# A change to a kernel

A Trainium2 kernel in Tile. Each change is traced through the code before it is run; then its result is given, and at the end why.

## The inputs

From the reference program:

~~~python
D_MODEL = 1024
BATCH = 1
SEQ = 256
DEPTH = 2
N_MIXERS = 2
N_ATTN_LAYERS = (DEPTH + 1) // 2
N_SSD_LAYERS = DEPTH // 2
MEM_LEN = 256
EPS = 1e-6
DA_HEAD_DIM = 64
DA_N_HEADS = D_MODEL // (2 * DA_HEAD_DIM)
DA_QK_WIDTH = DA_N_HEADS * 2 * DA_HEAD_DIM
DA_V_WIDTH = DA_N_HEADS * 2 * DA_HEAD_DIM
DA_IN_WIDTH = 2 * DA_QK_WIDTH + DA_V_WIDTH
Q_BLOCK = 128
ROPE_THETA = 10000.0
SSD_EXPAND = 2
SSD_D_INNER = SSD_EXPAND * D_MODEL
SSD_HEAD_DIM = 64
SSD_N_HEADS = SSD_D_INNER // SSD_HEAD_DIM
SSD_N_GROUPS = 8
SSD_HEADS_PER_GROUP = SSD_N_HEADS // SSD_N_GROUPS
SSD_D_STATE = 128
SSD_CONV_WIDTH = 4
SSD_CONV_DIM = SSD_D_INNER + 2 * SSD_N_GROUPS * SSD_D_STATE
SSD_IN_WIDTH = SSD_D_INNER + SSD_CONV_DIM + SSD_N_HEADS
SSD_CHUNK = 128
XA_N_HEADS = 4
XA_HEAD_DIM = D_MODEL // XA_N_HEADS
FFN_HIDDEN = 2816
kernel_name = "hybrid_diffattn_mamba2_macaron_memxattn"
~~~

The reference program's inputs, by name, type and shape:

~~~text
x: float32 [1, 256, 1024]
mem: float32 [1, 256, 1024]
positions: int32 [1, 256]
ffn1_norm: float32 [2, 1024]
ffn1_w_gate: float32 [2, 1024, 2816]
ffn1_w_up: float32 [2, 1024, 2816]
ffn1_w_down: float32 [2, 2816, 1024]
mix_norm: float32 [2, 1024]
da_w_in: float32 [1, 1024, 3072]
da_lambda_q1: float32 [1, 64]
da_lambda_k1: float32 [1, 64]
da_lambda_q2: float32 [1, 64]
da_lambda_k2: float32 [1, 64]
da_subln: float32 [1, 128]
da_w_out: float32 [1, 1024, 1024]
ssd_w_in: float32 [1, 1024, 6176]
ssd_conv_w: float32 [1, 4, 4096]
ssd_conv_b: float32 [1, 4096]
ssd_dt_bias: float32 [1, 32]
ssd_A_log: float32 [1, 32]
ssd_D: float32 [1, 32]
ssd_gnorm: float32 [1, 2048]
ssd_w_out: float32 [1, 2048, 1024]
xa_norm: float32 [2, 1024]
xa_mem_norm: float32 [2, 1024]
xa_w_q: float32 [2, 1024, 1024]
xa_w_kv: float32 [2, 1024, 2048]
xa_w_o: float32 [2, 1024, 1024]
ffn2_norm: float32 [2, 1024]
ffn2_w_gate: float32 [2, 1024, 2816]
ffn2_w_up: float32 [2, 1024, 2816]
ffn2_w_down: float32 [2, 2816, 1024]
final_norm: float32 [1024]
~~~

## The kernel

This version passes the check below. Parts that the changes do not touch are left out, as marked.

~~~python
from contextlib import ExitStack
import concourse.bass as bass
import concourse.tile as tile
from concourse import mybir
from concourse._compat import with_exitstack
F32 = mybir.dt.float32
F32R = mybir.dt.float32r
BF16 = mybir.dt.bfloat16
I32 = mybir.dt.int32
AF = mybir.ActivationFunctionType
ALU = mybir.AluOpType
AX = mybir.AxisListType
# ... lines 13 to 25 left out
    import math
    if v == 0.0:
        return 0.0
    m, e = math.frexp(v)
    return math.ldexp(round(m * 4096.0), e - 12)
def _pieces(step):
    from fractions import Fraction
    pi2 = Fraction(6283185307179586476925286766559005768394338798750211641949889184615632812572417997256069650684234135964296173026564613294187689219101164463450718816256962234900568205403877042211119289245897909860763928857621951331866892256951296467573566330542403818291297133846920697220908653296426787214521, 10**(len("6283185307179586476925286766559005768394338798750211641949889184615632812572417997256069650684234135964296173026564613294187689219101164463450718816256962234900568205403877042211119289245897909860763928857621951331866892256951296467573566330542403818291297133846920697220908653296426787214521") - 1))
    t = Fraction(step) / pi2
    t -= round(t)
    out = []
    for _ in range(3):
        c = Fraction(_b12(float(t)))
        out.append(float(c / Fraction(step)))
        t -= c
    return out
@with_exitstack
def trunk(ctx, tc, a, out):
    nc = tc.nc
    const = ctx.enter_context(tc.tile_pool(name="const", bufs=1))
    wp = ctx.enter_context(tc.tile_pool(name="wp", bufs=9))
    hp = ctx.enter_context(tc.tile_pool(name="hp", bufs=4))
    xp = ctx.enter_context(tc.tile_pool(name="xp", bufs=8))
    sp = ctx.enter_context(tc.tile_pool(name="sp", bufs=28))
    wk = ctx.enter_context(tc.tile_pool(name="wk", bufs=7))
    sm = ctx.enter_context(tc.tile_pool(name="sm", bufs=3))
    pacc = ctx.enter_context(tc.tile_pool(name="pacc", bufs=8, space=bass.MemoryType.PSUM))
    dram = ctx.enter_context(tc.tile_pool(name="dram", bufs=1, space=bass.MemoryType.DRAM))
    def slot(name, dt=F32):
        return sp.tile([P, 512], dt, name=name, tag="s")
    def acc(name):
        return pacc.tile([P, 512], F32, name=name, tag="acc")
    def small_ps(name):
        return pacc.tile([P, 512], F32, name=name, tag="acc")
    def work(name, n=512, dt=F32):
        return wk.tile([P, n], dt, name=name, tag="v", bufs=6) if n <= 256 else wk.tile([P, n], dt, name=name, tag="w")
    ident = const.tile([P, P], F32, name="ident")
    nc.scalar.dma_start(ident, a["cst"][:, C_ID:C_ID + P])
    rows0 = const.tile([KT + 1, P], F32, name="rows0")
    nc.scalar.dma_start(rows0, a["rows0"])
    h = [[const.tile([P, 512], F32, name=f"h{t}{c}") for c in range(2)] for t in range(2)]
    def load_x(c):
        for t in range(2):
            nc.sync.dma_start(h[t][c], a["x"][0, t * P:(t + 1) * P, c * 512:(c + 1) * 512])
    load_x(0)
    warm = slot("warm")
    nc.vector.memset(warm, 0.0)
    cst = const.tile([P, C_W - P], F32, name="cst")
    triu = cst[:, C_TRIU - P:C_TRIU]
    neghalf = const.tile([P, 16], F32, name="neghalf")
    nc.gpsimd.memset(neghalf, -0.5)
    class Pipe:
        def __init__(self):
            self.t = 0.0
            self.q = []
        def after(self, us, f):
            self.q.append((self.t + us, f))
        def pe(self, us):
            self.t += us
            while True:
                due = [e for e in self.q if e[0] <= self.t]
                if not due:
                    return
                self.run(min(due, key=lambda e: e[0]))
        def when(self, us, cond, f):
            self.after(us, lambda: f() if cond() else self.when(0.6, cond, f))
        def run(self, e):
            self.q.remove(e)
            e[1]()
        def need(self, lst, i):
            while i >= len(lst) or lst[i] is None:
                e = min(self.q, key=lambda e: e[0])
                self.t = max(self.t, e[0])
                self.run(e)
            return lst[i]
    pipe = Pipe()
    units = []
    written = []
    class W:
        def __init__(self, src, k0, nk, c0, n):
            self.src, self.k0, self.nk, self.c0, self.n = src, k0, nk, c0, n
            self.t = None
        def load(self, k=None, nk=None):
            if k is None:
                if self.t is not None:
                    return
                k, nk = 0, self.nk
            if self.t is None:
                t = wp.tile([P, 2048], F32, name="w", tag="w")
                self.t = t[:, :self.nk * self.n].rearrange("p (k c) -> p k c", c=self.n)
            r0 = (self.k0 + k) * P
            nc.sync.dma_start(self.t[:, k:k + nk, :], self.src[r0:r0 + nk * P, self.c0:self.c0 + self.n]
                              .rearrange("(k p) c -> p k c", p=P))
    class Pair:
        def __init__(self, parts, k0):
            self.parts, self.k0 = parts, k0
            self.t = None
        def load(self):
            if self.t is not None:
                return
            self.t = wp.tile([P, 2048], F32, name="w", tag="w").rearrange("p (k c) -> p k c", c=512)
            o = 0
            for src, c0, n in self.parts:
                nc.sync.dma_start(self.t[:, :, o:o + n], src[self.k0 * P:(self.k0 + 4) * P, c0:c0 + n]
                                  .rearrange("(k p) c -> p k c", p=P))
                o += n
    class Sum:
        def __init__(self, l, r, into=None):
            self.l, self.r, self.into, self.k0 = l, r, into, 0
            self.t = None
        def load(self):
            if self.t is not None:
                return
            self.l.load()
            if self.into is None:
                self.r.load()
                self.t = wp.tile([P, 2048], F32, name="w", tag="w").rearrange("p (k c) -> p k c", c=512)
            else:
                self.t = self.l.t
            w = self.r
            if self.into == "dma":
                for k in (0, 2):
                    r0 = (w.k0 + k) * P
                    nc.gpsimd.dma_start(self.t[:, k:k + 2, :], w.src[r0:r0 + 2 * P, w.c0:w.c0 + w.n]
# ... lines 150 to 156 stand in the diff
            self.hi = None
        def split(self):
            if self.hi is not None:
                return
            hi = hp.tile([P, 1024], F32R, name="whi", tag="hi")
            lo = hp.tile([P, 1024], F32R, name="wlo", tag="lo")
            ncol = sum(n for _, _, n in self.parts)
            self.hi, self.lo = (t[:, :self.nk * ncol].rearrange("p (k c) -> p k c", c=ncol) for t in (hi, lo))
            o = 0
            for w, c0, n in self.parts:
                w.load()
                src = w.t[:, self.k0 - w.k0:self.k0 - w.k0 + self.nk, c0:c0 + n]
                hv = self.hi[:, :, o:o + n]
                nc.scalar.copy(hv, src)
                self.eng.tensor_tensor(self.lo[:, :, o:o + n], src, hv.bitcast(F32), op=ALU.subtract)
                o += n
    grans = []
    done = [0]
    def ready(n):
        while done[0] < min(len(grans), n):
            grans[done[0]].split()
            done[0] += 1
    def use(gr):
        for g in gr:
            ready(g.at + AHEAD + 1)
            yield g
    def run_units():
        for gs, _ in units:
            for g in gs:
                g.at = len(grans)
                grans.append(g)
        E = mybir.EngineType
        with tc.manual_schedule(engines={E.PE, E.DVE, E.Activation, E.SP}):
            begin(first_norm)
            for gs, f in units[:2]:
                f(*gs)
        for gs, f in units[2:written[0]]:
            f(*gs)
        with tc.manual_schedule(engines={E.PE}):
            for gs, f in units[written[0]:written[1]]:
                f(*gs)
        for gs, f in units[written[1]:]:
            f(*gs)
    def mm3(o, lh, ll, rh, rl, start, stop, onto=False):
        nc.tensor.matmul(o, lhsT=lh, rhs=rh, start=start, stop=False, skip_group_check=onto)
        nc.tensor.matmul(o, lhsT=lh, rhs=rl, start=False, stop=False, skip_group_check=onto)
        nc.tensor.matmul(o, lhsT=ll, rhs=rh, start=False, stop=stop, skip_group_check=onto)
    def proj(kind, src, c0, ncol, norm, name, fins, eng=None):
        nk = 2048 // ncol
        ws = [W(src, k, nk, c0, ncol) for k in range(0, KT, nk)]
        for i, fin in enumerate(fins):
            def run(*gr, fin=fin):
                ps = v2(acc(name))
                for g in use(gr):
                    for k in range(g.nk):
                        kt = g.k0 + k
                        xh, xl = pipe.need(norm.x, kt)
                        for j in range(2):
                            js = slice(j * P, (j + 1) * P)
                            flags = (kt == 0 and j == 0, kt == KT - 1 and j == 1)
                            if kind == "a":
                                mm3(ps[:, j, :], g.hi[:, k, js], g.lo[:, k, js], xh, xl, *flags)
                            else:
                                mm3(ps[:, j, :], xh[:, js], xl[:, js], g.hi[:, k, :], g.lo[:, k, :], *flags)
                        pipe.pe(0.72)
                fin(ps)
            units.append(([Gran(k, 4, (ws[k // nk], 256 * i, 256), eng=eng if k and not i else None) for k in (0, 4)], run))
    def columns(src, c0, norm, name, fins):
        ws = [W(src, k, 4, c0, 512) for k in (0, 4)]
        out = []
        for i, fin in enumerate(fins):
            box = []
            for k0 in (0, 4):
                def step(g, fin=fin, box=box):
                    if not box:
                        box.append(v2(acc(name)))
                    for k in range(g.nk):
                        kt = g.k0 + k
                        xh, xl = pipe.need(norm.x, kt)
                        for j in range(2):
                            js = slice(j * P, (j + 1) * P)
                            mm3(box[0][:, j, :], g.hi[:, k, js], g.lo[:, k, js], xh, xl,
                                kt == 0 and j == 0, kt == KT - 1 and j == 1)
                        pipe.pe(0.72)
                    if g.k0:
                        fin(box[0])
                out.append((Gran(k0, 4, (ws[k0 // 4], 256 * i, 256)), step))
        return out
    def wide(parts, norm, name, fin, eng=None, single=False):
        ws = [[W(src, k, 4, c0, n) for k in range(0, KT, 4)] for src, c0, n in parts]
        def run(*gr):
            ps = [acc(name) for _ in range(2)]
            for g in use(gr):
                for k in range(g.nk):
                    kt = g.k0 + k
                    xh, xl = pipe.need(norm.x, kt)
                    if single and kt < 4:
                        for i, (l, r) in enumerate(((xh, g.hi), (xl, g.hi), (xh, g.lo))):
                            for t in range(2):
                                nc.tensor.matmul(ps[t], lhsT=l[:, t * P:(t + 1) * P], rhs=r[:, k, :],
                                                 start=kt == 0 and i == 0, stop=False)
                        pipe.pe(1.36)
                        continue
                    for t in range(2):
                        ts = slice(t * P, (t + 1) * P)
                        mm3(ps[t], xh[:, ts], xl[:, ts], g.hi[:, k, :], g.lo[:, k, :], kt == 0, kt == KT - 1)
                        pipe.pe(0.68)
            fin(ps)
        cut = [(k, 1) for k in range(KT)] if single else ((0, 2), (2, 2), (4, 2), (6, 2))
        units.append(([Gran(k, nk, *((w[k // 4], 0, n) for w, (_, _, n) in zip(ws, parts)),
                            eng=eng if k in ((3, 5) if single else (6,)) else None) for k, nk in cut], run))
    def stream(parts, norm, name, fin):
        ws = [Pair(parts, k) for k in range(0, KT, 4)]
        ps = []
        def step(g):
            if not ps:
                ps.extend(acc(name) for _ in range(2))
            for k in range(g.nk):
                kt = g.k0 + k
                xh, xl = pipe.need(norm.x, kt)
                for t in range(2):
                    ts = slice(t * P, (t + 1) * P)
                    mm3(ps[t], xh[:, ts], xl[:, ts], g.hi[:, k, :], g.lo[:, k, :], kt == 0, kt == KT - 1)
                    pipe.pe(0.68)
            if kt == KT - 1:
# ... lines 282 to 294 stand in the diff
        def s(i):
            return lambda k: tuple(v[:, k * P:(k + 1) * P] for v in pipe.need(mix, i))
        plan = [(x1, s(0)), (b11, a(0, 0)), (b22, s(1)), (x2, s(2)), (b21, a(0, 1)), (x3, s(3)), (x4, a(1, 1))]
        out = []
        for i in order:
            w, lhs = plan[i]
            for k0 in (0, 2):
                def step(g, i=i, lhs=lhs, k0=k0):
                    if not k0:
                        banks[i] = banks[ONTO[i]] if i in ONTO else acc("seven")
                    for k in range(k0, k0 + 2):
                        lh, ll = lhs(k)
                        mm3(banks[i], lh, ll, g.hi[:, k - k0, :], g.lo[:, k - k0, :], k == 0 and i < 2, k == 3, onto=i in ONTO)
                        pipe.pe(0.68)
                    if k0:
                        for w in {0: (x2, x3), 3: (x4,)}.get(i, ()):
                            w.load()
                        after(i, banks)
                out.append((Gran(w.k0 + k0, 2, (w, 0, 512)), step))
        return out
    def share(hosts, s, counts):
        out, hosts = [], list(hosts)
        for i, n in enumerate(counts):
            out += hosts[:n] + s[2 * i:2 * i + 2]
            hosts = hosts[n:]
        return out + hosts
    def weave(steps):
        def run(*gr):
            for g, (_, f) in zip(use(gr), steps):
                f(g)
        units.append(([g for g, _ in steps], run))
    def down(src, half, ks, lhs, banks, first, last):
        def step(g):
            if not banks:
                banks.extend(acc("out") for _ in range(2))
            for k in range(g.nk):
                kt = g.k0 + k
                for t in range(2):
                    xh, xl = pipe.need(lhs, kt)
                    ts = slice(t * P, (t + 1) * P)
                    mm3(banks[t], xh[:, ts], xl[:, ts], g.hi[:, k, :], g.lo[:, k, :], kt == first, kt == end)
                    pipe.pe(0.68)
                if kt == end:
                    last(half, banks)
        end = ks[-1][0] + ks[-1][1] - 1 if last else -1
        return [(Gran(k, 2, (w, 0, 512)), step) for w in [W(src, k0, nk, half * 512, 512) for k0, nk in ks]
                for k in range(w.k0, w.k0 + w.nk, 2)]
    def out_b(src, nkt, lhs, fin, order, hooks={}):
        banks = [[], []]
        first, last = order[0], order[-1] + 3
        def run(*gr, half):
            if not banks[half]:
                banks[half] += [acc("out") for _ in range(2)]
            for g in use(gr):
                for k in range(g.nk):
                    kt = g.k0 + k
                    for t in range(2):
                        xh, xl = pipe.need(lhs, kt)
                        ts = slice(t * P, (t + 1) * P)
                        mm3(banks[half][t], xh[:, ts], xl[:, ts], g.hi[:, k, :], g.lo[:, k, :], kt == first, kt == last)
                        pipe.pe(0.68)
                    if kt == last:
                        fin(half, banks[half])
        for half, k0 in [(c, k) for k in order for c in range(2)]:
            if (half, k0) in hooks:
                units.append(([], hooks[half, k0]))
            w = W(src, k0, 4, half * 512, 512)
            for k in range(k0, k0 + 4, 2):
                units.append(([Gran(k, 2, (w, 0, 512))], lambda *gr, half=half: run(*gr, half=half)))
    def split_act(dst_hi, dst_lo, src, scale):
        if not isinstance(src, (list, tuple)):
            dst_hi, dst_lo, src, scale = [dst_hi], [dst_lo], [src], [scale]
        for h_, s_, c_ in zip(dst_hi, src, scale):
            nc.scalar.activation(h_, s_, AF.Copy, scale=c_)
        for h_, l_, s_, c_ in zip(dst_hi, dst_lo, src, scale):
            nc.vector.scalar_tensor_tensor(l_, s_, c_, h_.bitcast(F32), op0=ALU.mult, op1=ALU.subtract)
    def rpow(src, scale, n, name, eps=EPS):
        m = sm.tile([P, 16], F32, name="msq", tag="msq")
        nc.vector.tensor_scalar(m[:, :n], src, scale, eps, op0=ALU.mult, op1=ALU.add)
        c = sm.tile([P, 16], F32, name=name, tag=name)
        nc.gpsimd.tensor_tensor(c[:, :n], m[:, :n], neghalf[:, :n], op=ALU.pow)
        return c
    def combine(y, out, waits, pre=()):
# ... lines 378 to 380 left out
        def mix(i, l, r, op):
# ... lines 382 to 391 left out
        steps = [*pre, lambda: mix(0, part(1, 0), part(1, 1), ALU.subtract), lambda: cut(0),
                 lambda: mix(2, 0, part(0, 0), ALU.subtract), lambda: mix(1, 2, part(0, 1), ALU.add), lambda: cut(1),
                 lambda: cut(2), lambda: mix(3, part(0, 0), part(1, 0), ALU.subtract), lambda: cut(3)]
        for f, w in zip(steps, waits):
            pipe.after(w, f)
    class Norm:
# ... lines 398 to 407 left out
        def square(self, c):
# ... lines 409 to 412 left out
            if self.n == 2:
                s = sm.tile([P, 16], F32, name="nsum", tag="nsum")
                nc.vector.tensor_tensor(s[:, 0:2], self.ss[:, 0:2], self.ss[:, 2:4], op=ALU.add)
# ... lines 416 to 431 left out
        def put(self, k, *pss):
# ... lines 433 to 435 left out
            if self.mixes:
                if units and self is not first_norm:
# ... lines 438 to 443 left out
        def blocks(self):
# ... lines 445 to 448 left out
            def full(p):
                for j in range(2):
                    xh, xl = self.x[2 * p + j]
                    nc.vector.tensor_tensor(v2(self.y[p])[:, j, :], xh.bitcast(F32), xl.bitcast(F32), op=ALU.add)
# ... lines 453 to 457 left out
        def add(self, c):
# ... lines 459 to 465 left out
    def upd(scale, norm):
        def fin(c, ps):
            for t in range(2):
                if scale == 1.0:
                    nc.vector.tensor_tensor(h[t][c], ps[t], h[t][c], op=ALU.add)
                else:
                    nc.vector.scalar_tensor_tensor(h[t][c], ps[t], scale, h[t][c], op0=ALU.mult, op1=ALU.add)
            norm.add(c)
        return fin
    cols0 = const.tile([P, KT + 1], F32, name="cols0")
    def begin(norm):
# ... lines 477 to 506 left out
        def second():
# ... lines 508 to 512 left out
        pipe.after(2.7, second)
# ... lines 514 to 516 left out
    first_norm = nrm = Norm(cols0, mixes=True)
# ... lines 518 to 560 left out
    def mem_prep():
# ... lines 562 to 566 left out
        nc.vector.tensor_tensor(mss[:, 4:6], mss[:, 0:2], mss[:, 2:4], op=ALU.add)
        nc.vector.tensor_scalar(mcol[:, 2:4], mss[:, 4:6], 1.0 / D, EPS, op0=ALU.mult, op1=ALU.add)
# ... lines 569 to 586 left out
    def lam_col():
# ... lines 588 to 590 left out
        nc.vector.tensor_reduce(lam[:, 0:2], pr, axis=AX.X, op=ALU.add)
# ... lines 592 to 597 left out
    def rope_tables():
# ... lines 599 to 610 left out
        for step in (2.0 ** 19, 2.0 ** 7, 2.0 ** -5):
            big = 1.5 * 2.0 ** 23 * step
            part = work("part", S)
            v.tensor_scalar(part, rest, big, big, op0=ALU.add, op1=ALU.subtract)
# ... lines 615 to 621 left out
            v.tensor_scalar(k, f, 12582912.0, 12582912.0, op0=ALU.add, op1=ALU.subtract)
            v.tensor_tensor(f, f, k, op=ALU.subtract)
            v.scalar_tensor_tensor(f, part, c2, f, op0=ALU.mult, op1=ALU.add)
            if first:
                v.scalar_tensor_tensor(tot, part, c3, f, op0=ALU.mult, op1=ALU.add)
                first = False
            else:
                v.scalar_tensor_tensor(f, part, c3, f, op0=ALU.mult, op1=ALU.add)
                v.tensor_tensor(tot, tot, f, op=ALU.add)
        v.scalar_tensor_tensor(tot, rest, 1.0 / TWO_PI, tot, op0=ALU.mult, op1=ALU.add)
        k = work("whole2", S)
        v.tensor_scalar(k, tot, 12582912.0, 12582912.0, op0=ALU.add, op1=ALU.subtract)
# ... lines 634 to 636 left out
        v.tensor_scalar(neg, neg, -1.0, 0.25, op0=ALU.mult, op1=ALU.add)
# ... lines 638 to 641 left out
    def ffn_hidden(nm, l, norm, fin, tail, extra=None):
# ... lines 643 to 650 left out
        def gate_fin(c):
            def fin(ps):
                if c == 0:
                    pipe.after(T["gate"], gated(c, ps, 512))
                else:
                    gated(c, ps, 512)()
            return fin
        def up_fin(c, o=0, n=512):
            def fin(ps):
                if o:
                    gated(c, ps, n)()
                us = box.pop(c)
                for t in range(2):
                    nc.vector.scalar_tensor_tensor(us[t][:, :n], ps[t][:, o:o + n], norm.col[:, t:t + 1], us[t][:, :n],
                                                   op0=ALU.mult, op1=ALU.mult)
                pipe.after(T["hid"], lambda: turn(c, us, n))
                extras(c)
            return fin
        def extras(c):
            for i in (2 * c, 2 * c + 1):
                if extra and i in extra:
                    extra[i]()
        def seven_fin(c):
            us, t = {}, {}
            def after(i, b):
                v = nc.vector
                def copy():
                    t[i] = work(f"p{i}")
                    nc.scalar.copy(t[i], b[i])
                def c12():
                    us[0] = t[3]
                    v.tensor_tensor(us[0], b[2], t[3], op=ALU.subtract)
                    nc.scalar.copy(b[2], t[1])
                    nc.scalar.activation(us[0], us[0], AF.Silu, scale=norm.col[:, 0:1])
                def c22():
                    us[1] = t[0]
                    v.tensor_tensor(t[0], t[0], b[5], op=ALU.subtract)
                    nc.scalar.activation(t[0], t[0], AF.Silu, scale=norm.col[:, 1:2])
                    if c == 4:
                        extras(6)
                def up(r):
                    v.scalar_tensor_tensor(us[r], b[i], norm.col[:, r:r + 1], us[r], op0=ALU.mult, op1=ALU.mult)
                    if r:
                        pipe.after(T["hid"], lambda: turn(c, [us[0], us[1]], 512))
                        extras(c)
                pipe.after(0.7, {0: copy, 1: copy, 3: copy, 2: c12, 5: c22, 4: lambda: up(0), 6: lambda: up(1)}[i])
            return after
        def turn(c, us, n):
            for i in range(0, n // P, 2):
                tp = v2(small_ps("htp"))
                for j in range(2):
                    for t in range(2):
                        nc.tensor.transpose(tp[:, j, t * P:(t + 1) * P], us[t][:, (i + j) * P:(i + j + 1) * P], ident)
                hi = v2(slot("hid_hi", F32R))
                lo = v2(slot("hid_lo", F32R))
                nc.scalar.copy(hi, tp)
                nc.vector.tensor_tensor(lo, tp, hi.bitcast(F32), op=ALU.subtract)
                for j in range(2):
                    hid[4 * c + i + j] = (hi[:, j, :], lo[:, j, :])
        wg, wu = a[nm + "_w_gate"][l], a[nm + "_w_up"][l]
        wide([(wg, 0, 512)], norm, "gate", gate_fin(0), **({} if units else dict(single=True, eng=nc.gpsimd)))
        c = HID // 512
        half = stream([(wg, c * 512, 256), (wu, c * 512, 256)], norm, "gateup", up_fin(c, 256, 256))
        five, six = [0, 1, 1, 1, 1, 0, 1], [1, 1, 1, 1, 1, 0, 1]
        if norm is first_norm:
            wide([(wu, 0, 512)], norm, "up", up_fin(0))
            n = half + stream([(wg, 512, 512)], norm, "gate", gate_fin(1)) + stream([(wu, 512, 512)], norm, "up", up_fin(1))
            counts = {2: [5, 1, 1, 1, 1, 1, 1], 3: [1, 1, 2, 1, 1, 1, 1], 4: [1, 1, 1, 1, 1, 1, 1]}
        else:
            n = stream([(wu, 0, 512)], norm, "up", up_fin(0)) + half
            counts = {1: six, 2: five, 3: six, 4: five}
        wd = a[nm + "_w_down"][l]
        def part(half, ps):
            def go():
                for t in range(2):
                    nc.vector.scalar_tensor_tensor(h[t][half], ps[t], 0.5, h[t][half], op0=ALU.mult, op1=ALU.add)
            pipe.after(0.7, go)
        d0 = down(wd, 0, [(0, 4), (20, 2), (4, 4), (8, 4), (12, 4), (16, 4)], hid, [], 0, fin)
        d1 = down(wd, 1, [(0, 4), (20, 2), (4, 4), (8, 4)], hid, [], 0, part)
        for i, j in ((0, 2), (2, 3), (3, 5), (5, 7)):
# ... lines 731 to 737 stand in the diff
        tail = tail(hid, wd)
        weave(steps + d0[7:9] + tail[:1] + d0[9:] + tail[1:])
    def ffn(nm, l, norm, nxt, extra=None):
        fin = upd(0.5, nxt)
        ffn_hidden(nm, l, norm, fin, lambda hid, wd: down(wd, 1, [(12, 4), (16, 4)], hid, [], 12, fin), extra)
    def diff_attention(norm, nxt, kv):
        w_in = a["da_w_in"][0]
        tab = {}
        qk = {}
        ats = {}
        ot = [None] * 8
        held = []
        def tables():
            t = const.tile([P, 6, 32], F32, name="cossinr")
            for i in range(2):
                nc.vector.tensor_scalar(t[:, i, :], cos[:, i, :], norm.col[:, i:i + 1], None, op0=ALU.mult)
                nc.vector.tensor_scalar(t[:, 2 + i, :], sin[:, i, :], norm.col[:, i:i + 1], None, op0=ALU.mult)
            nc.vector.tensor_scalar(t[:, 4:6, :], t[:, 2:4, :], -1.0, None, op0=ALU.mult)
            tab["t"] = t
        def rope(ps, key):
            b4 = [P, 8, 2, 32]
            r = "p (h x f) -> p h x f"
            rot = []
            for t in range(2):
                c, s, n = (tab["t"][:, i + t, :] for i in (0, 2, 4))
                x = ps[t].rearrange(r, x=2, f=32)
                t1, t2 = slot("rt1"), slot("rt2")
                nc.vector.tensor_tensor(t1.rearrange(r, x=2, f=32), x, c.unsqueeze(1).unsqueeze(1).broadcast_to(b4), op=ALU.mult)
                o = t2.rearrange(r, x=2, f=32)
                b3 = [P, 8, 32]
                nc.vector.tensor_tensor(o[:, :, 0, :], x[:, :, 1, :], n.unsqueeze(1).broadcast_to(b3), op=ALU.mult)
                nc.vector.tensor_tensor(o[:, :, 1, :], x[:, :, 0, :], s.unsqueeze(1).broadcast_to(b3), op=ALU.mult)
                nc.gpsimd.tensor_tensor(t1, t1, t2, op=ALU.add)
                rot.append(t1)
            def turn():
                for i in range(2):
                    tp = v2(small_ps("qkt"))
                    for j in range(2):
                        for t in range(2):
                            f = (2 * i + j) * P
                            nc.tensor.transpose(tp[:, j, t * P:(t + 1) * P], rot[t][:, f:f + P], ident)
                    q = v2(slot("qk"))
                    nc.scalar.copy(q, tp)
                    qk[key[0], 2 * key[1] + i] = q
                if key[0] == "k":
                    for i in range(4):
                        pipe.after(T["probs"][i], lambda i=i: probs(2 * key[1] + i // 2, i % 2))
            pipe.after(T["rot"], turn)
        def proj_fin(key):
            def fin(ps):
                if key == ("k", 1):
                    kv.fetch()
                if not tab:
                    def late():
                        tables()
                        rope(ps, key)
                    pipe.after(T["gate"], late)
                    return
                rope(ps, key)
            return fin
        def probs(c, j):
            q, k = qk["q", c], qk["k", c]
            st = sm.tile([P, 16], F32, name="st", tag="st")
            ps = []
            sc = [acc("sc") for _ in range(2)]
            rows = [slice(64 * b, 64 * b + 64) for b in range(2)]
            for b, r in enumerate(rows):
                nc.tensor.matmul(sc[b][:, 0:128], lhsT=q[r, j, 0:128], rhs=k[r, j, 0:128], start=True, stop=False)
            for b, r in enumerate(rows):
                nc.tensor.matmul(sc[b][:, 128:384], lhsT=q[r, j, 128:256], rhs=k[r, j, :], start=False, stop=False)
            for b in range(2):
                nc.tensor.matmul(sc[b].rearrange("p (i k) -> p i k", k=P)[:, 0:3:2, :], lhsT=id_bf, rhs=mask_bf,
                                 start=False, stop=True)
            for b in range(2):
                s = sc[b]
                nc.vector.tensor_reduce(st[:, 2 * b:2 * b + 1], s[:, 0:128], axis=AX.X, op=ALU.max, negate=True)
                nc.vector.tensor_reduce(st[:, 2 * b + 1:2 * b + 2], s[:, 128:384], axis=AX.X, op=ALU.max, negate=True)
                nc.vector.tensor_scalar(st[:, 4 + 2 * b:6 + 2 * b], st[:, 2 * b:2 * b + 2], 0.125, None, op0=ALU.mult)
                p = work("p", 384)
                nc.scalar.activation(p[:, 0:128], s[:, 0:128], AF.Exp, scale=0.125,
# ... lines 818 to 823 left out
            for qb, sl in ((0, slice(0, 128)), (1, slice(128, 384))):
                nc.vector.tensor_scalar(ps[0][:, sl], ps[0][:, sl], st[:, 12 + qb:13 + qb], None, op0=ALU.mult)
                nc.vector.scalar_tensor_tensor(ps[0][:, sl], ps[1][:, sl], st[:, 14 + qb:15 + qb], ps[0][:, sl],
                                               op0=ALU.mult, op1=ALU.add)
# ... lines 828 to 835 left out
        def v_fin(c0):
            def fin(pv):
                for c in range(c0, c0 + 2):
                    v = v2(slot("v"))
                    cs = slice((c - c0) * 256, (c - c0 + 1) * 256)
                    for t in range(2):
                        nc.scalar.activation(v[:, t, :], pv[t][:, cs], AF.Copy, scale=norm.col[:, t:t + 1])
                    pipe.when(T["heads"] + 1.5 * (c - c0), lambda c=c: {2 * c, 2 * c + 1} <= ats.keys(), lambda c=c, v=v: heads(c, v))
                if c0 == 0:
# ... lines 845 to 878 left out
        out_b(a["da_w_out"][0], KT, ot, upd(1.0, nxt), (0, 4), {(0, 0): kv.fetch, (0, 4): kv.mix})
# ... lines 880 to 885 left out
    class MemKV:
# ... lines 887 to 897 left out
        def mix(self):
# ... lines 899 to 931 left out
    def cross_attention(l, norm, kv, nxt):
# ... lines 933 to 1009 left out
        weave(share(q, seven((wkv, 1024), (wkv, 1536), kv.x, kv.s, mv_fin()), [2, 1, 1, 2, 1, 1, 0]))
        out_b(a["xa_w_o"][l], KT, ot, upd(1.0, nxt), (4, 0))
    def ssd(norm, nxt, kv):
# ... lines 1013 to 1028 left out
        def z0_dt_unit():
            w, w2 = W(w_in, 0, KT, 0, 256), W(w_in, 0, KT, 6144, 32)
            def run(*gr):
                ps = [acc("zdt")[:, :288] for _ in range(2)]
                for g in use(gr):
                    for k in range(g.nk):
                        kt = g.k0 + k
# ... lines 1036 to 1048 left out
        def dt_steps(pd):
# ... lines 1050 to 1054 left out
            for t in range(2):
                v.tensor_tensor(xd[:, t, :], pd[t], dtb, op=ALU.add)
            v.scalar_tensor_tensor(u, xd, -1.0, xd, op0=ALU.mult, op1=ALU.min)
            tc.keep_in_program_order(nc.scalar.activation(nega, alog, AF.Exp))
            def second():
                nc.scalar.activation(u, u, AF.Exp)
                pipe.after(1.0, third)
            def third():
                v.tensor_scalar(s, u, 2.0, None, op0=ALU.add)
# ... lines 1064 to 1067 left out
                for c in (15, 13, 11, 9, 7, 5, 3):
                    v.scalar_tensor_tensor(dt, dt, 2.0 / c, s2, op0=ALU.add, op1=ALU.mult)
                v.scalar_tensor_tensor(dt, dt, 2.0, s, op0=ALU.add, op1=ALU.mult)
                v.scalar_tensor_tensor(dt, xd, 0.0, dt, op0=ALU.max, op1=ALU.add)
# ... lines 1072 to 1075 left out
            pipe.after(1.0, second)
# ... lines 1077 to 1114 left out
        def conv(ps, ch, name, wait):
# ... lines 1116 to 1124 left out
            def others(j):
                for k in (2, 1, 0):
                    d = 3 - k
                    v.scalar_tensor_tensor(o[:, j, d:], ps[:, j, :S - d], tap(k, j), o[:, j, d:],
                                           op0=ALU.mult, op1=ALU.add)
# ... lines 1130 to 1132 left out
        def silu2(dst, src, keep, eng):
            th = work("th")
            if isinstance(src, list):
                for t in range(2):
                    nc.scalar.activation(th[:, t * S:(t + 1) * S], src[t], AF.Tanh, scale=0.5)
                for t in range(2):
                    v.scalar_tensor_tensor(dst[:, t, :], th[:, t * S:(t + 1) * S], 1.0, src[t], op0=ALU.add, op1=ALU.mult)
            else:
                th = v2(th)
                nc.scalar.activation(th, src, AF.Tanh, scale=0.5)
                eng.scalar_tensor_tensor(dst, th, 1.0, keep, op0=ALU.add, op1=ALU.mult)
# ... lines 1144 to 1158 left out
        def group(g):
# ... lines 1160 to 1209 left out
            def inner():
# ... lines 1211 to 1218 left out
                def go():
# ... lines 1220 to 1222 left out
                    v.tensor_tensor(s["y"], py, s["xn"], op=ALU.add)
                    pipe.when(3.2, lambda: "zs" in s, state)
                pipe.after(evac, go)
            def state():
# ... lines 1227 to 1231 left out
                def gate():
                    yo = work("yo", S)
                    v.scalar_tensor_tensor(r4(yo), r4(pof), 0.5, b4(eacs[:, hs]), op0=ALU.mult, op1=ALU.mult)
                    v.tensor_tensor(y[:, 1, :], y[:, 1, :], yo, op=ALU.add)
# ... lines 1236 to 1284 left out
        out_b(a["ssd_w_out"][0], 16, yt, upd(1.0, nxt), (0, 4, 8, 12), {(1, 4): kv.fetch, (0, 8): kv.prep, (1, 8): kv.mix})
        written.append(len(units))
    def last(norm):
# ... lines 1288 to 1300 left out
        def evac(o, t, q):
            yv = y[t][q // 2][:, q % 2 * 256:q % 2 * 256 + 256]
            nc.vector.scalar_tensor_tensor(yv, o, 0.5, yv, op0=ALU.mult, op1=ALU.add)
# ... lines 1304 to 1306 left out
            if q == 2:
                nc.vector.tensor_reduce(fss[:, 8 + t:9 + t], fss[:, 4 * t:4 * t + 3], axis=AX.X, op=ALU.add)
                nc.vector.tensor_scalar(fss[:, 8 + t:9 + t], fss[:, 8 + t:9 + t], 1.0 / D, EPS,
                                        op0=ALU.mult, op1=ALU.add)
            rc = fss[:, 12 + t:13 + t]
            if q == 3:
                nc.vector.scalar_tensor_tensor(fss[:, 10 + t:11 + t], fss[:, 4 * t + 3:4 * t + 4], 1.0 / D,
                                               fss[:, 8 + t:9 + t], op0=ALU.mult, op1=ALU.add)
# ... lines 1315 to 1333 left out
        def run(*gr):
            ready(gr[-1].at + AHEAD)
            last_ = gr[-1].k0 + gr[-1].nk == 20
            for t, c0, c1 in [(0, 0, 512), (1, 0, 256), (1, 256, 512)]:
                if (t, c0) not in banks:
                    banks[t, c0] = acc("fin")[:, :c1 - c0]
                b = banks[t, c0]
                for g in gr:
                    for k in range(g.nk):
                        kt = g.k0 + k
                        mms(b, t, g, k, slice(c0, c1), kt, kt == 12, kt == 19)
                if last_:
                    for q in range((c1 - c0) // 256):
                        evac(b[:, q * 256:(q + 1) * 256], t, 2 + c0 // 256 + q)
        def tail(hid_, wd):
            hid.append(hid_)
            gr.extend(Gran(k, 2, (w, 0, 512)) for w in [W(wd, k, 4, 512, 512) for k in (12, 16)] for k in (w.k0, w.k0 + 2))
# ... lines 1351 to 1379 left out
    data = {nm: np.ascontiguousarray(p[nm]) for nm in _INS}
# ... lines 1381 to 1398 left out
def kernel(**inputs):
# ... lines 1400 to 1403 left out
    for nm, v in _pack(inputs).items():
        arrays[f"in_{nm}_dram"] = v
        aps[nm] = nc.dram_tensor(f"in_{nm}_dram", v.shape, mybir.dt.from_np(v.dtype), kind="ExternalInput").ap()
# ... lines 1407 to 1411 left out
~~~

## The check

Each version is built for the chip and then run in the instruction-level simulator with its race detector on. The run must end, and the outputs must be finite and agree with the reference within bounds. A version can fail by a data race, a semaphore race, a deadlock, NaN or inf, wrong values, a read of memory that it has not written, or a refusal by the build. The simulator fills memory that was never written with NaN and refuses most reads of bytes that still belong to an earlier tile. Tile gives a tile its slot at its first write; tiles of one tag take their slots in the order in which the code first writes them, while other ready work may be reordered; a deadlock over slots is found when the kernel is built.

## Change 1, to the kernel above

~~~diff
--- before.py
+++ after.py
@@ -150,7 +150,11 @@
                                         .rearrange("(k p) c -> p k c", p=P), accum_op=ALU.add)
             else:
                 w.load()
-                nc.vector.tensor_tensor(self.t, self.l.t, w.t, op=ALU.add)
+                if self.into != "pool":
+                    nc.vector.tensor_tensor(self.t, self.l.t, w.t, op=ALU.add)
+                    return
+                for k in range(4):
+                    nc.gpsimd.tensor_tensor(self.t[:, k, :], self.t[:, k, :], w.t[:, k, :], op=ALU.add)
     class Gran:
         def __init__(self, k0, nk, *parts, eng=None):
             self.k0, self.nk, self.parts, self.eng = k0, nk, parts, eng or nc.vector
@@ -282,13 +286,13 @@
                 fin(ps)
         return [(Gran(k, 2, (ws[k // 4], 0, 512)), step) for k in (0, 2, 4, 6)]
     ONTO = {2: 0, 4: 0, 3: 1, 5: 1, 6: 1}
-    def seven(b1, b2, x, mix, after, order=(0, 1, 2, 3, 5, 4, 6), second="dma"):
+    def seven(b1, b2, x, mix, after, order=(0, 1, 2, 3, 5, 4, 6), second="dma", third="dma"):
         b11, b21 = (W(b1[0], k, 4, b1[1], 512) for k in (0, 4))
         b12, b22 = (W(b2[0], k, 4, b2[1], 512) for k in (0, 4))
         x1 = Sum(b11, b12)
         x2 = Sum(x1, b22, second)
         x4 = Sum(x2, b21, "dma")
-        x3 = Sum(b12, b22, "dma")
+        x3 = Sum(b12, b22, third)
         banks = {}
         def a(t, h):
             return lambda k: tuple(v[:, t * P:(t + 1) * P] for v in pipe.need(x, 4 * h + k))
@@ -731,7 +735,8 @@
             n += d0[i:j] + d1[i:j]
         steps = []
         for c, k in counts.items():
-            s = seven((wu, c * 512), (wg, c * 512), norm.x, norm.s, seven_fin(c), (1, 0, 3, 2, 5, 4, 6), "dve")
+            s = seven((wu, c * 512), (wg, c * 512), norm.x, norm.s, seven_fin(c), (1, 0, 3, 2, 5, 4, 6), "dve",
+                      "pool" if norm is first_norm else "dma")
             steps += share(n[:sum(k)], s, k)
             n = n[sum(k):]
         assert not n
~~~

### Trace

1. The diff, in order.
   - `Sum.load`: the final `else` branch gains a case. Any `into` except `"pool"` keeps the single DVE add and returns. `"pool"` issues four `nc.gpsimd.tensor_tensor` adds on `self.t[:, k, :]`. Buffers: `wp` tiles, tag "w", 9 slots.
   - `seven`: new argument `third="dma"`, and `x3 = Sum(b12, b22, third)`.
   - `ffn_hidden`: passes `"pool"` when `norm is first_norm`, else `"dma"`. `second` stays `"dve"`.
   - No PSUM bank, explicit semaphore or pool declaration changes.

2. Control flow of the first hunk. For `x1 = Sum(b11, b12)`, `into` is None: both operands load, a new tile becomes `self.t`, the `else` branch is taken, and `None != "pool"` gives the DVE add and return. For `x2` with `"dve"`, `self.t = self.l.t`, `b22.load()` runs, then the DVE add `x1.t = x1.t + b22.t`. Nothing but the Pool loop follows the return in `load`, since `class Gran` comes next. For `"dma"`, the earlier branch is untouched. These three paths emit what they did before.

3. The new path, for `x3`. `self.l.load()` acts on `b12`, and `self.t = self.l.t` because `into` is not None. `w = self.r` is `b22`, and `w.load()` fills it or returns if it is already loaded. Then k = 0, 1, 2, 3 adds columns 0:512, 512:1024, 1024:1536 and 1536:2048 of the two tiles. `W(..., 4, ..., 512)` gives nk = 4 and n = 512, so `self.t` and `w.t` are both [128, 4, 512], 2048 floats. Each operand is [128, 512] F32 and the four cover the tile exactly once. No index leaves the tile.

4. Legality. All operands are F32 in SBUF, from `wp`. The Trainium skill's GPSIMD page forbids PSUM to this engine and lists two-input elementwise adds as slower than on VectorE. Output in place on the first input has identical patterns, so each element is read before its own replacement. This closes on the operands themselves.

5. Does `b12.t` hold plain `b12` when Pool adds to it? Its readers are `x1`'s DVE add and the new add. It appears in the plan only through `x1` and `x3`: plan items are x1, b11, b22, x2, b21, x3, x4. With order (1, 0, 3, 2, 5, 4, 6), the granules are b11, x1, x2, b22, x3, b21, x4. `x1.load()` comes when `x1`'s first granule is split, before `x3` in code. So the DVE add reading `b12.t` is recorded first, and the Pool write is a write after that read, which Tile tracks by tile accesses. The value is not lost for `x1`.

6. Does `b22.t` hold plain `b22`? Under the diff, `b22` is the right operand of both `x2` and `x3`. `x2` writes `x1.t`; `x3` writes `b12.t`. Nothing writes `b22.t` except its own load. In a `seven` with a different order it could matter whether `b22` is loaded before, but `w.load()` handles the missing case. For these calls, `{0: (x2, x3)}` runs at the end of i = 0: `x2.load()` loads `b22` if lookahead has not, then `x3.load()` finds it. The DMA completes before either add by a tracked dependency.

7. Values. The old form accumulated the DRAM copy of `b22` into `b12.t`, giving b12 + b22. The new form adds the SBUF copy of the same region: `W(b2[0], 4, 4, b2[1], 512)` reads rows 512 to 1023 in the same `(k p) c -> p k c` layout. F32 elementwise addition computes in fp32. The product using plan item 5 sees the same operand.

8. Readers of `x3`. Its granules are `Gran(0, 2, (x3, 0, 512))` and `Gran(2, 2, ...)`. `split` calls `w.load()`, a no-op after the first, then ACT copies `hi` and an engine subtracts for `lo`, reading slices 0:2 or 2:4. Those reads follow the four Pool writes in code, so RAW waits are placed by Tile. Pool adds to distinct k touch distinct columns; no Pool instruction reads what another core wrote in the previous one, since each core stays in its own 16 partitions. The GPSIMD page's stale-read warning therefore does not bite.

9. Could slots deadlock? One `seven` first-writes five "w" tiles: b11, b12, x1, b22, b21. `x2` and `x4` reuse x1's, `x3` reuses b12's. That count is unchanged against 9 slots. What changes is that `b22`'s slot also waits for four Pool adds. In this order `x3.load()` is coded at the end of i = 0 or earlier, while `b22` still must be multiplied at plan item 2.

10. Step 9 fixes the adds before the matmuls of `b22`, but lookahead may have split `b22` by then, so its release could indeed come later than before. What do the adds wait on? The loads of b12 and b22 and `x1`'s DVE add, all earlier in code. The adds need no new "w" slot, these three take theirs earlier in code, and none needs a PSUM bank or a later PE result. So a later tile waiting for b22's slot waits on work that can always finish; no cycle forms.

11. Pool order. For c = 2, 3 and 4, the Pool stream holds x3's four adds, then x4's two accumulating DMAs, which wait for the last splits of x2. `x4.load()` is coded at the end of i = 3, after x3's adds. The next `seven` adds come later still. Pool is absent from every `manual_schedule` engine set, so the scheduler can also place them by readiness. DVE and Pool contention over the shared port costs time and is released at each instruction's end.

12. Scope. The condition is `norm is first_norm`, a name assigned before the FFN calls run. Its counts have keys 2, 3, 4, so three calls take the new path. Other `seven` callers pass no `third` and keep `"dma"`. The positional call gives order, `"dve"`, then the third value, matching the signature. The value of `AHEAD` is in left-out lines; coded order of loads is safe for any value, because `load` is guarded and `x1` precedes `x2` and `x3` in granules.

13. Weighing. The riskiest new access is the in-place Pool write to `b12.t` after `x1` read it. It is closed by `x1.load()` standing earlier in code and by tracked tile dependencies. The longer life of `b22` closes because the adds depend only on earlier work. No fault is found; the forecast is a pass, with residual doubt over slots and scheduling in unseen lines.

Verdict before the run: it passes the check (chance of passing: 88 in 100).

### Result

The version passed the check. It also gave the right result on a Trainium2 chip.

## Why change 1 passed

A near version read memory that it had not written, or went out of bounds:

~~~text
RuntimeError: Attempt to read data for sbuf tensor w_586 (id: 142) accessed memory that's potentially conflicting with
  - w_142 (line 115, id: 42)
~~~

From that version to this one:

~~~diff
--- before.py
+++ after.py
@@ -107,5 +107,4 @@
             self.t = None
         def load(self, k=None, nk=None):
-            if self.t is None: print("W", self.k0, self.c0, self.n)
             if k is None:
                 if self.t is not None:
@@ -145,5 +144,4 @@
                 self.t = self.l.t
             w = self.r
-            print("SUM", self.into, self.t.tensor.name if hasattr(self.t,'tensor') else dir(self.t)[:50], "r", w.t.tensor.name if w.t is not None and hasattr(w.t,'tensor') else w.t, "k0", w.k0, w.c0)
             if self.into == "dma":
                 for k in (0, 2):
@@ -153,5 +151,5 @@
             else:
                 w.load()
-                if self.into == "dve":
+                if self.into != "pool":
                     nc.vector.tensor_tensor(self.t, self.l.t, w.t, op=ALU.add)
                     return
~~~

The dangerous spot is the default `into=None` of `x1 = Sum(b11, b12)`. That path allocates a fresh tile, `self.t = wp.tile(...)`, which nothing has written. Its first write must be an add that reads `self.l.t` and `w.t`, and `nc.vector.tensor_tensor(self.t, self.l.t, w.t, op=ALU.add)` does exactly that.

The Pool loop instead takes `self.t[:, k, :]` as its first input. It is sound only where `self.t` is `self.l.t`, already loaded. `if self.into != "pool":` with its `return` keeps None off that loop. The only "pool" Sum is `x3 = Sum(b12, b22, third)`, whose tile is the loaded `b12`.

The near version tested `if self.into == "dve":`. None fell through, so the first Pool add read the fresh tile before any write. The simulator refused a read of w_586 whose bytes conflicted with the earlier w_142. w_586 is likely an `x1` tile and w_142 an earlier holder of the slot; the message names no instruction.

The rule that most reads of bytes still belonging to an earlier tile are refused comes from the check and the message. The operand choice comes from the code. The overwrite of `b12` is safe because `x1`'s add, its other reader, is recorded first.

The trace in hindsight. The forecast was right. Step 2 decided it: it followed `into` as None, found "a new tile becomes `self.t`", and kept it on the DVE add through `None != "pool"`. Step 3 showed that the Pool tile is the loaded `b12`. Neither step said that the loop would read unwritten bytes if None reached it, and step 13 named the overwrite of `b12.t` as the riskiest access instead. Step 12's "Other `seven` callers pass no `third`" rests partly on left-out lines, as does the slot closure of steps 9 and 10 for surrounding tiles. The pass settles the build and slot doubt for this version; the right result on the chip covers that run.

To carry over. When an add into a separate destination gains an in-place variant, check for every value of the selecting argument, the default included, whether the destination tile was already written, because the in-place form reads it.
